# A change to a kernel

A Trainium2 kernel in raw Bass. Each change is traced through the code before it is run; then its result is given, and at the end why.

## The inputs

From the reference program:

~~~python
D_MODEL = 1024
BATCH = 1
SEQ = 512
DEPTH = 1
DEC_BATCH = 8
DEC_SEQ = 1
PAST_LEN = 1024
PAGE_SIZE = 128
GLA_HEADS = 4
GLA_DK = D_MODEL // 2 // GLA_HEADS
GLA_DV = D_MODEL // GLA_HEADS
GLA_QK_W = GLA_HEADS * GLA_DK
GLA_V_W = GLA_HEADS * GLA_DV
GLA_GATE_RANK = 16
GLA_GATE_NORM = 16.0
GLA_CHUNK = 64
ATT_GROUPS = ((128, 1), (512, 4), (2048, 16))
ATT_HEADS_PER_GROUP = 8
ATT_HEAD_DIM = 64
ATT_HEADS = ATT_HEADS_PER_GROUP * len(ATT_GROUPS)
ATT_W = ATT_HEADS * ATT_HEAD_DIM
ATT_OUT_W = ATT_HEADS_PER_GROUP * ATT_HEAD_DIM
ATT_BLOCK = 128
REL_BUCKETS = 32
REL_MAX_DIST = 2048
FFN_HIDDEN = 2816
CONV_W = 3
N_ADA = 6
EPS = 1e-6
SPLIT_SIZES = (GLA_QK_W, GLA_QK_W, GLA_V_W, GLA_V_W, GLA_GATE_RANK, ATT_W, ATT_W, ATT_W, D_MODEL, D_MODEL)
SPLIT_IDX = [int(s) for s in np.cumsum(SPLIT_SIZES)[:-1]]
kernel_name = 'hybrid_gla_dilated_adaln_step'
_drawn_inputs = setup_inputs
def setup_inputs(seed: int = 0) -> dict:
    key = jax.random.key(seed)
    ks = iter(jax.random.split(key, 32))
    def nrm(shape, scale):
        return jax.random.normal(next(ks), shape, jnp.float32) * scale
    in_w = int(sum(SPLIT_SIZES))
    wl = [min(w, PAST_LEN) for w, _ in ATT_GROUPS]
    return {
        'x_prompt': nrm((BATCH, SEQ, D_MODEL), 1.0),
        'x_sample': nrm((DEC_BATCH, DEC_SEQ, D_MODEL), 1.0),
        'state_gla': nrm((DEPTH, DEC_BATCH, GLA_HEADS, GLA_DK, GLA_DV), 0.5),
        'cache_win1': nrm((DEPTH, DEC_BATCH, wl[0], 2, ATT_HEADS_PER_GROUP, ATT_HEAD_DIM), 1.0),
        'cache_win2': nrm((DEPTH, DEC_BATCH, wl[1], 2, ATT_HEADS_PER_GROUP, ATT_HEAD_DIM), 1.0),
        'cache_win3': nrm((DEPTH, DEC_BATCH, wl[2], 2, ATT_HEADS_PER_GROUP, ATT_HEAD_DIM), 1.0),
        'state_conv': nrm((DEPTH, DEC_BATCH, CONV_W - 1, FFN_HIDDEN), 1.0),
        'c_prompt': nrm((BATCH, D_MODEL), 1.0),
        'c_sample': nrm((DEC_BATCH, D_MODEL), 1.0),
        'w_ada': nrm((DEPTH, D_MODEL, N_ADA * D_MODEL), 0.5 * D_MODEL ** -0.5),
        'b_ada': nrm((DEPTH, N_ADA * D_MODEL), 0.02),
        'norm1_g': 1.0 + nrm((DEPTH, D_MODEL), 0.02),
        'w_in': nrm((DEPTH, D_MODEL, in_w), D_MODEL ** -0.5),
        'gla_wg2': nrm((DEPTH, GLA_GATE_RANK, GLA_QK_W), GLA_GATE_RANK ** -0.5),
        'gla_bg': nrm((DEPTH, GLA_QK_W), 0.1),
        'gla_norm_g': 1.0 + nrm((DEPTH, GLA_DV), 0.02),
        'w_branch_a': nrm((DEPTH, GLA_V_W, D_MODEL), GLA_V_W ** -0.5),
        'w_branch_b': nrm((DEPTH, ATT_OUT_W, D_MODEL), ATT_OUT_W ** -0.5),
        'w_out': nrm((DEPTH, D_MODEL, D_MODEL), D_MODEL ** -0.5),
        'rel_bias': nrm((REL_BUCKETS, ATT_HEADS), 0.5),
        'norm2_g': 1.0 + nrm((DEPTH, D_MODEL), 0.02),
        'w_up': nrm((DEPTH, D_MODEL, 2 * FFN_HIDDEN), D_MODEL ** -0.5),
        'conv_w': nrm((DEPTH, CONV_W, FFN_HIDDEN), CONV_W ** -0.5),
        'conv_b': nrm((DEPTH, FFN_HIDDEN), 0.02),
        'w_down': nrm((DEPTH, FFN_HIDDEN, D_MODEL), FFN_HIDDEN ** -0.5),
        'normf_g': 1.0 + nrm((D_MODEL,), 0.02),
    }
def setup_inputs(seed=0):
    import zlib
    import numpy as np
    out = dict(_drawn_inputs(seed))
    spreads = {}
    factors = {'gla_norm_g': 8.0, 'rel_bias': 4.499, 'norm2_g': 2.986, 'conv_b': 8.0, 'normf_g': 2.799}
    for name, (base, spread) in spreads.items():
        noise = np.random.default_rng([zlib.crc32(name.encode()), seed]).standard_normal(out[name].shape)
        drawn = base * np.exp(spread * noise) if base else spread * noise
        out[name] = jnp.asarray(drawn.astype(out[name].dtype))
    for name, factor in factors.items():
        out[name] = (out[name] * factor).astype(out[name].dtype)
    return out
~~~

## The kernel

This version passes the check below. Parts that the changes do not touch are left out, as marked.

~~~python
import concourse.bass as bass
from concourse import mybir
from contextlib import ExitStack
import numpy as np
F32 = mybir.dt.float32
R32 = mybir.dt.float32r
ACT = mybir.ActivationFunctionType
ALU = mybir.AluOpType
AX = mybir.AxisListType
P = 128
D = 1024
KD = D // P
TP = 512
NS = 8
T = TP + NS
HT = T // 2
NC = 1 + NS
GH, GDK, GDV = 4, 128, 256
# ... lines 19 to 21 left out
AH, AE = 8, 64
NG = 3
AG = AH * AE
FH = 2816
KF = FH // P
EPS = 1e-6
UW = 16 * P
NEG = -1e30
BND = AE + 2
BW = 384
SK = P + 1
WIN = (128, 512, 1024)
DIL = (1, 4, 16)
# ... lines 35 to 43 left out
V_N1, V_N2, V_NF, V_GN, V_BA = 0, KD, 2 * KD, 3 * KD, 3 * KD + 2
# ... lines 45 to 54 left out
def stream(w):
    out = []
    def cols(kind, src, c0, m, kt=KD, k0=0):
# ... lines 58 to 61 left out
    def add(names, phase):
# ... lines 63 to 82 left out
    for kind, src, n in (("bb", "w_branch_b", 2), ("ba", "w_branch_a", 4), ("wo", "w_out", 4)):
# ... lines 84 to 112 left out
def program(nc, w, o, con):
# ... lines 114 to 132 left out
    with ctx:
# ... lines 134 to 144 left out
        vec = sb("vec", [P, NV1 + NV2])
# ... lines 146 to 148 left out
        ident, tri, gmask, flip, ones = (cst[:, P * i:P * i + P] for i in range(5))
        AW = 30720
        FX = 2 * KF * T
        FT = FX + KD * T
# ... lines 153 to 162 left out
        ps = ctx.enter_context(nc.psum_tensor("ps", [P, 8, 512], F32))
        def at(off, *shape, parts=P):
            n = int(np.prod(shape))
            assert off + n <= AW, (off, shape)
            v = arena[0:parts, off:off + n]
            if len(shape) == 2:
                v = v.rearrange("p (a b) -> p a b", b=shape[1])
            return v
# ... lines 171 to 174 left out
        def dram(name, *shape):
            return nc.dram_tensor(name, shape, F32, kind="Internal").ap()
        xd = dram("x_feature_major", P, KD * T)
# ... lines 178 to 184 stand in the diff
        tile_read = {"act": sem("tile_read_act"), "dve": sem("tile_read_dve")}
        outs, caches_moved = sem("outs"), sem("caches_moved")
        n_outs = [0]
        S = {}
        def s(name):
            if name not in S:
                S[name] = sem(name)
            return S[name]
        class Chain:
            def __init__(self, name):
                self.sem, self.n = sem(name), 0
            def link(self, eng, ins):
                self.n += 1
                ins.then_inc(self.sem, 1)
                eng.wait_ge(self.sem, self.n)
        dch, ach = Chain("dve_chain"), Chain("act_chain")
# ... lines 201 to 203 left out
        for g in range(NG):
            pieces = 2 if g == 2 else 1
            for b in range(NS):
                n = (WIN[g] - 1) * D // P
                src = w[f"cache_win{g + 1}"][b].rearrange("t n -> (t n)")[D:WIN[g] * D].rearrange("(p n) -> p n", n=n)
                dst = o[f"win{g + 1}_s"][b].rearrange("t n -> (t n)")[0:(WIN[g] - 1) * D].rearrange("(p n) -> p n", n=n)
# ... lines 210 to 236 left out
        def load(sp, slot, sources):
            for block, src in sources:
                k, n = src.shape[1], src.shape[2]
                dst = wraw[:, slot, P * block:P * block + k * n].rearrange("p (k n) -> p k n", k=k)
                sp.dma_start(dst, src).then_inc(w_dma[slot], 16)
        def split_hi(act, v):
# ... lines 243 to 250 left out
            act.activation(whi[:, v % 2, 0:n], wraw[:, u % 2, 0:n], ACT.Copy).then_inc(hi_ready, 1)
# ... lines 252 to 263 left out
        def three_pass(pe, n, slot, blocks, H, L, k0=0, begin=True, end=True):
# ... lines 265 to 290 left out
        def copy_tiles(act, u, dst, m0, between=None):
            x = U[u]
            split_hi(act, x["i"] + 1)
            for m in range(x["mt"]):
# ... lines 295 to 305 left out
                act.activation(halves(to), banks(n), ACT.Copy).then_inc(tile_read["act"], 1)
# ... lines 307 to 346 left out
        def stream_sp(sp, us):
            for u in us:
                issue(sp, u + 3)
                store_spilled(sp, u)
# ... lines 351 to 375 left out
        def ada_turn_dve(dve, a):
            dve.wait_ge(ada_turned, a + 1)
            dve.tensor_tensor(mod[:, 2 * a:2 * a + 2, :],
                              ps[:, 6, 480:480 + 2 * NC].rearrange("p (m c) -> p m c", m=2),
                              vec[:, V_BA + 2 * a:V_BA + 2 * a + 2].unsqueeze(2).to_broadcast([P, 2, NC]),
                              ALU.add).then_inc(ada_read, 1)
        def norm_pe(pe, i, tmp):
            pe.wait_ge(s("sq_added"), (KD - 1) * (i + 1))
            for a in range(2):
                last = pe.matmul(ps[:, 4 + a, 0:HT], ones, tmp["t"][:, a * HT:a * HT + HT], start=True, stop=True)
            last.then_inc(s("sq_summed"), 1)
        def newton(dve, v, y, t, r):
            dch.link(dve, dve.tensor_tensor(t, y, y, ALU.mult))
            dch.link(dve, dve.scalar_tensor_tensor(t, t, -0.5, v, ALU.mult, ALU.mult))
            return dve.scalar_tensor_tensor(r, t, 1.5, y, ALU.add, ALU.mult)
        def square_act(act, i, k, X, tmp):
            if k >= 2:
                act.wait_ge(s("sq_added"), (KD - 1) * i + max(1, k - 2))
            act.activation(tmp["sq"][:, k % 2, :], X[:, k, :], ACT.Square).then_inc(s("sq_ready"), 1)
        def square_dve(dve, i, k, tmp):
            if k < 1:
                return
            dve.wait_ge(s("sq_ready"), KD * i + k + 1)
            if k >= 2:
                dve.wait_ge(s("sq_added"), (KD - 1) * i + k - 1)
            dve.tensor_tensor(tmp["t"], tmp["sq"][:, 0, :] if k == 1 else tmp["t"], tmp["sq"][:, k % 2, :], ALU.add)\
               .then_inc(s("sq_added"), 1)
        def rstd_dve(dve, i, tmp):
            dve.wait_ge(s("sq_summed"), i + 1)
            dve.tensor_scalar(halves(tmp["v"]), ps[:, 4:6, 0:HT], 1.0 / D, EPS, ALU.mult, ALU.add)\
               .then_inc(s("ms_ready"), 1)
            dve.wait_ge(s("rs_ready"), i + 1)
            dch.link(dve, newton(dve, tmp["v"], tmp["y"], tmp["t"], tmp["r"]))
        def norm_act(act, i, tmp):
            act.wait_ge(s("ms_ready"), i + 1)
            ach.link(act, act.activation(tmp["y"], tmp["v"], ACT.Ln))
            act.activation(tmp["y"], tmp["y"], ACT.Exp, scale=-0.5).then_inc(s("rs_ready"), 1)
        def modulate_dve(dve, i, X, tmp, gcol, shift, scale):
# ... lines 414 to 419 left out
            for k in range(KD):
# ... lines 421 to 426 left out
                dve.tensor_tensor(h[:, TP:T], h[:, TP:T], mod[:, shift + k, 1:NC], ALU.add).then_inc(s("h_ready"), 1)
# ... lines 428 to 430 left out
        def modulate_act(act, i, tmp, shift):
            for k in range(KD):
# ... lines 433 to 437 left out
                act.activation(actH[:, k, :], h, ACT.Copy).then_inc(s("h_hi"), 1)
        xT1 = at(0, KD, T)
        xin = at(4160, 4, D)
        n1 = norm_temps(8256)
# ... lines 442 to 448 left out
        with nc.Block() as block:
# ... lines 450 to 473 left out
            def _(act):
                act.wait_ge(s("prep_T"), 1)
                act.activation(sig1, ps[:, 4, 0:NC * KD], ACT.Sigmoid).then_inc(s("c_sig"), 1)
                for k in range(KD):
                    act.wait_ge(s("x_T"), k + 1)
                    act.activation(xT1[:, k, 0:TP], ps[:, k % 4, :], ACT.Copy).then_inc(s("x_evac"), 1)
# ... lines 480 to 490 left out
            def _(dve):
# ... lines 492 to 495 left out
                dve.tensor_copy(vec[:, 0:NV1], ps[:, 6, 0:NV1]).then_inc(s("vec_ready"), 1)
                dve.wait_ge(s("vec_ready"), 1)
                for a in range(8):
# ... lines 499 to 501 left out
                    if a == 3:
                        dve.wait_ge(s("prep_T"), 4)
                        dve.tensor_copy(vec[:, NV1:NV1 + NV2], ps[:, 4, NV1:NV1 + NV2])
# ... lines 505 to 514 stand in the diff
            def _(pe):
                pe.wait_ge(s("early_in"), 128)
                pe.transpose(ps[:, 4, 0:NC * KD], crow, ident[0:NC * KD, 0:NC * KD]).then_inc(s("prep_T"), 1)
                pe.transpose(ps[:, 6, 0:NV1], v1row, ident[0:NV1, 0:NV1]).then_inc(s("prep_T"), 1)
                pe.wait_ge(s("c_silu"), 1)
                for a in range(8):
# ... lines 521 to 534 left out
                    if a == 0:
                        for k in range(KD):
                            last = pe.transpose(ps[:, 5, NS * k:NS * k + NS], xsin[:, P * k:P * k + P], ident[0:NS, 0:NS])
                        last.then_inc(s("prep_T"), 1)
                    if a == 3:
                        pe.wait_ge(s("late_in"), 48)
                        pe.wait_ge(s("x_all"), 1)
                        pe.transpose(ps[:, 4, NV1:NV1 + NV2], v2row, ident[0:NV2, 0:NV2]).then_inc(s("prep_T"), 1)
# ... lines 543 to 549 stand in the diff
        gk, gq, gv = at(0, 4, T), at(2080, 4, T), at(4160, KD, T)
        vtok = at(10400, 4, D)
# ... lines 552 to 556 left out
        ktS, vtS = at(26848, 512, parts=NS), at(27360, D, parts=NS)
# ... lines 558 to 568 left out
        AQKV = [at(4160, 12, T), at(10400, 12, T)]
        def update_bank(c):
            return ps[:, 4 + 2 * (c % 2) + c // 4, GDV * (c // 2 % 2):GDV * (c // 2 % 2) + GDV]
        def phase(name):
            return [u for u, x in enumerate(U) if x.get("phase") == name]
        def logsig_act(act, z, ta, tb, name, i):
            ach.link(act, act.activation(ta, z, ACT.Abs))
            ach.link(act, act.activation(ta, ta, ACT.Exp, scale=-1.0))
            act.activation(tb, ta, ACT.Ln, bias=1.0).then_inc(s(name), 1)
        GLA_IN, GLA = phase("gla_in"), phase("gla")
        DESTS = {"gk": gk, "gq": gq, "gv": gv}
# ... lines 580 to 586 stand in the diff
            if m >= 2:
                pe.wait_ge(s("v_tok"), m - 1)
            pe.wait_ge(tile_read["act"], freed[V_TILE0 + m])
            for t in range(4):
                last = pe.transpose(ps[:, 4 + m % 2, P * t:P * t + P], gv[:, m, P * t:P * t + P], ident)
            last.then_inc(s("v_T"), 1)
        def v_act(act, m):
            act.wait_ge(s("v_T"), m + 1)
            act.activation(vtok[:, :, P * m:P * m + P], ps[:, 4 + m % 2, :].rearrange("p (t i) -> p t i", t=4), ACT.Copy)\
# ... lines 596 to 626 left out
        def gla_pe(pe):
# ... lines 628 to 636 left out
            for h in range(GH):
# ... lines 638 to 678 left out
                pe.wait_ge(s("o_sq"), h + 1)
                for vt in range(2):
# ... lines 681 to 686 stand in the diff
                                 start=True, stop=True)
            last.then_inc(s("z_ready"), 1)
            yield
            def read_out(b):
                pe.wait_ge(s("gs_new"), b + 1)
                for h in range(GH):
# ... lines 693 to 715 left out
        def gla_act(act):
# ... lines 717 to 719 left out
            act.activation(vtS.rearrange("p (a b) -> p a b", a=2), ps[0:NS, 6:8, :], ACT.Copy).then_inc(s("kvs"), 1)
            yield
            for h in range(GH):
# ... lines 723 to 726 left out
                act.activation(X4, X4, ACT.Exp).then_inc(s("e24"), 1)
                act.activation(X5, X1, ACT.Exp).then_inc(s("e5"), 1)
# ... lines 729 to 731 left out
                act.activation(kdtok, ps[:, 6, :], ACT.Copy).then_inc(s("kd_tok"), 1)
# ... lines 733 to 735 left out
                act.activation(oT2[:, 2 * h:2 * h + 2, 0:TP], ps[:, 4:6, :], ACT.Copy)
                act.activation(sq2, ps[:, 4:6, :], ACT.Square).then_inc(s("o_sq"), 1)
                yield
                act.wait_ge(s("o_v"), h + 1)
# ... lines 740 to 745 stand in the diff
            act.activation(ebS.rearrange("p h b -> p (h b)"), gS, ACT.Exp, scale=1.0 / 16).then_inc(s("ebs"), 1)
            yield
# ... lines 748 to 750 left out
            ach.link(act, act.activation(rsT, rsV, ACT.Ln))
            act.activation(rsT, rsT, ACT.Exp, scale=-0.5).then_inc(s("o_rs"), 1)
            yield
        def gla_dve(dve):
            yield
            for h in range(GH):
# ... lines 757 to 783 left out
                for c in range(NCH):
                    add = update_bank(c)
                    if c == 0:
                        ins = dve.tensor_copy(Sall[:, 0, :], add)
                    else:
                        ins = dve.scalar_tensor_tensor(Sall[:, c, :], Sall[:, c - 1, :],
# ... lines 790 to 795 left out
                dve.tensor_scalar(aTm, ps[:, 6, :], 1.0 / GDV, EPS, ALU.mult, ALU.add).then_inc(s("o_v"), 1)
                dve.wait_ge(s("o_rs"), h + 1)
                dch.link(dve, newton(dve, aTm, Bt, X2, X4))
                for vt in range(2):
                    last = dve.scalar_tensor_tensor(oT2[:, 2 * h + vt, 0:TP], oT2[:, 2 * h + vt, 0:TP],
# ... lines 801 to 806 stand in the diff
            dve.tensor_scalar(kmask[:, 0, :], ktS, ident[0:NS, 0:1], None, ALU.mult).then_inc(s("kmask"), 1)
# ... lines 808 to 811 left out
            for b in range(NS):
                dve.wait_ge(s("kv_outer"), b + 1)
                if b + 1 < NS:
                    dve.tensor_scalar(kmask[:, (b + 1) % 2, :], ktS, ident[0:NS, b + 1:b + 2], None, ALU.mult)\
# ... lines 816 to 829 left out
            dve.tensor_scalar(rsV, ps[:, 7, 0:32], 1.0 / GDV, EPS, ALU.mult, ALU.add).then_inc(s("o_v"), 1)
# ... lines 831 to 838 left out
        with nc.Block() as block:
# ... lines 840 to 844 left out
            def _(pool):
# ... lines 846 to 851 left out
                def store_state(b):
                    pool.wait_ge(s("gs_new"), b + 1)
                    pool.dma_start(o["gla_s"][b].rearrange("h p v -> p h v"),
                                   Sring[:, b % 2, :].rearrange("p (h v) -> p h v", h=GH)).then_inc(s(f"gs_out{b % 2}"), 16)
                pool.wait_ge(s("o_done"), GH)
# ... lines 857 to 866 left out
            def _(act):
# ... lines 868 to 871 left out
                act.activation(halves(lrT[0:GR, :]), ps[0:GR, 2 * (x["tile0"] % 2):2 * (x["tile0"] % 2) + 2, 0:HT], ACT.Copy).then_inc(tile_read["act"], 1)
# ... lines 873 to 939 left out
        NK = (P, P, P // 2)
# ... lines 941 to 944 left out
        def cache_rows(g, b, kv):
            v = w[f"cache_win{g + 1}"][b].rearrange("(i c) n -> c i n", c=DIL[g])[0]
            return v[:, AG * kv:AG * kv + AG]
        def bias_sp(sp):
            sp.dma_start(relb[0:32, :], w["rel_bias"]).then_inc(s("relb_in"), 16)
            sp.dma_start(onehot, con["onehot"]).then_inc(s("relb_in"), 16)
            sp.wait_ge(s("bvec_ready"), NG)
            sp.dma_start(bd.rearrange("(g h) n -> h g n", g=NG), bvec).then_inc(s("bias_spilled"), 16)
            sp.wait_ge(s("bias_spilled"), 16)
            for g in range(NG):
                lo, hi = BC[g]
                src = bass.AP(bd.tensor, g * AH * BW, [[1, P], [BW, AH], [1, hi - lo]])
                sp.dma_start(hank[:, :, lo:hi], src).then_inc(s("hank_in"), 16)
        def bias_pe(pe):
            pe.wait_ge(s("relb_in"), 32)
            pe.wait_ge(s("relb_ready"), 1)
            for g in range(NG):
                pe.matmul(ps[0:AH, 4 + g, 0:BW], relb[:, AH * g:AH * g + AH], onehot[:, BW * g:BW * g + BW],
                          start=True, stop=True).then_inc(s("bvec_T"), 1)
                last = pe.matmul(ps[0:NS * AH, 7, SK * g:SK * g + SK], relbS[:, g, :],
                                 onehot[:, NG * BW + SK * g:NG * BW + SK * g + SK], start=True, stop=True)
            last.then_inc(s("sbias_T"), 1)
        def flip_pe(pe, h):
            if h == 0:
                pe.wait_ge(s("hank_in"), 16 * NG)
                pe.wait_ge(s("av_tok"), 4)
# ... lines 971 to 973 left out
        def flip_act(act, h):
            act.wait_ge(s("flipped"), h + 1)
            act.activation(biasT[:, h, :], ps[:, 4 + h % 2, :], ACT.Copy).then_inc(s("bias_ready"), 1)
        def bias_dve(dve):
            dve.memset(relb[32:33, :], 1.0)
            dch.link(dve, dve.memset(sc[:, NG - 1, :], 0.0))
            dve.wait_ge(s("relb_in"), 32)
            for g in range(NG):
                last = dve.tensor_copy(relbS[:, g, :].rearrange("p (b h) -> p b h", h=AH),
                                       relb[:, AH * g:AH * g + AH].unsqueeze(1).to_broadcast([33, NS, AH]))
            last.then_inc(s("relb_ready"), 1)
            for g in range(NG):
                dve.wait_ge(s("bvec_T"), g + 1)
                dve.tensor_copy(bvec[:, g, :], ps[0:AH, 4 + g, 0:BW]).then_inc(s("bvec_ready"), 1)
# ... lines 988 to 998 stand in the diff
                    last = pe.transpose(ps[:, 4 + c % 2, P * m:P * m + P], A[:, 8 + m, rows(g, c)], ident)
# ... lines 1000 to 1003 left out
            for i, c in enumerate(KOUT[g]):
# ... lines 1005 to 1015 left out
            pe.wait_ge(s("av_tok"), 4 * g + 4)
            pe.wait_ge(s("k_tok"), K0[g] + len(KOUT[g]))
            for a in range(3):
                for m in range(4):
                    last = pe.transpose(ps[0:NS, 4 + a, P * m:P * m + P], A[:, 4 * a + m, TP:T], ident)
# ... lines 1021 to 1029 stand in the diff
            for c in KOUT[g]:
                yield
# ... lines 1032 to 1038 left out
            act.wait_ge(s("new_T"), g + 1)
            act.activation(qkS[:, 0:2, :], ps[0:NS, 4:6, :], ACT.Copy)
# ... lines 1041 to 1050 stand in the diff
                dve.wait_ge(s("ak_T"), n + 1)
                if n >= 2:
# ... lines 1053 to 1064 left out
        def heads_tok_sp(sp, g):
            for i, c in enumerate(KOUT[g]):
# ... lines 1067 to 1069 left out
                sp.wait_ge(s("av_tok"), 4 * g + c + 1)
# ... lines 1071 to 1074 left out
            sp.dma_start(o[f"win{g + 1}_s"][:, last, 0:AG], qkS[:, 1, :]).then_inc(outs, 16)
            sp.dma_start(o[f"win{g + 1}_s"][:, last, AG:2 * AG], vnew[:, g, :]).then_inc(outs, 16)
# ... lines 1077 to 1120 left out
        def attend_dve(dve, g):
# ... lines 1122 to 1127 left out
            for j, (c, hs, keys) in enumerate(st):
# ... lines 1129 to 1137 left out
                dve.scalar_tensor_tensor(sv, ps[:, 4 + n % 2, 0:nh * J].rearrange("p (h k) -> p h k", k=J), SCALE,
                                         biasT[:, hs, lo:hi], ALU.mult, ALU.add).then_inc(s("s_read"), 1)
# ... lines 1140 to 1153 left out
        def attend_act(act, g):
            st = steps(g)
            for j in range(len(st) + 1):
                if j < len(st):
# ... lines 1158 to 1162 left out
                    for i in range(nh):
                        b0 = BND * (h0 + 2 * i)
# ... lines 1165 to 1168 left out
                if j >= 1:
# ... lines 1170 to 1176 left out
                    act.activation(PT[:, n % 2, 0:k], ps[:, 6, 0:k], ACT.Copy).then_inc(s("pT_ready"), 1)
                yield
            yield
        def attend_sp(sp, g):
            for c in range(4):
                sp.wait_ge(s("o_read"), 4 * g + c + 1)
                sp.wait_ge(s("p_ready"), J0[g] + (4 if g == 0 else 2) * (c + 1))
                dst = gd[g][P * c:P * c + P, :] if g == 0 else gd[g].rearrange("(i c) n -> c i n", c=4)[c]
                sp.dma_start(dst, bnd[:, c % 2, :]).then_inc(s(f"g_out{c % 2}"), 16)
        def sample_sp(sp, g, samples):
            for b in samples:
# ... lines 1188 to 1190 left out
                sp.dma_start(kring[0:NK[g], b % 2, :], cache_rows(g, b, 0)).then_inc(s(f"kc_in{b % 2}"), 16)
# ... lines 1192 to 1247 left out
        for g in range(NG - 1):
            with nc.Block() as block:
                us, here, there = phase(f"att{g}"), AQKV[g], AQKV[1 - g]
# ... lines 1251 to 1260 stand in the diff
                @block.scalar
                def _(act):
                    stream_act(act, us, there, attention_act(act, g), n_steps)
                @block.vector
                def _(dve):
                    stream_dve(dve, us, attention_dve(dve, g), n_steps)
                @block.tensor
                def _(pe):
                    stream_pe(pe, us, attention_pe(pe, g, here), n_steps)
# ... lines 1270 to 1274 left out
        cmb = at(16640, 2, NG * AH * BND)
# ... lines 1276 to 1279 left out
        VSTEPS = 6
        VB = NG * NS // VSTEPS
        vring = at(4160, 3 * VB, AG)
        JOIN_STEPS = 5 + 2 + 1 + VSTEPS
        def join_pe(pe):
# ... lines 1285 to 1317 left out
            for n in range(NG * NS):
# ... lines 1319 to 1325 stand in the diff
                                     stop=n == NG * NS - 1 and f == 3, skip_group_check=True)
# ... lines 1327 to 1329 left out
        def join_act(act):
            for j in range(5):
                if j < 4:
                    act.wait_ge(s("join_d"), j + 1)
                    act.activation(cw[1], cw[0], ACT.Exp).then_inc(s("join_e"), 1)
# ... lines 1335 to 1341 left out
            act.activation(SS, SS, ACT.Exp, bias=small[0:NR, 0:1], accum_out=small[0:NR, 1:2]).then_inc(s("sm_p"), 1)
# ... lines 1343 to 1345 left out
            for r in range(2):
                q = slice(AE * r, AE * r + AE)
                last = act.activation(b2H[q, 0:4, TP:T],
                                      ps[q, 4, 0:NR].rearrange("p (f b r) -> p f b r", f=4, r=2)[:, :, :, r], ACT.Copy)
            last.then_inc(s("os_hi"), 1)
            yield
        def join_dve(dve):
            d, e, wd, al = cw
            mn, den, rd, _ = cw8
# ... lines 1355 to 1361 stand in the diff
                    dve.tensor_tensor(d, mn.unsqueeze(1).to_broadcast([P, NG, AH]), C[:, :, :, AE], ALU.subtract)\
                       .then_inc(s("join_d"), 1)
                    dve.wait_ge(s("join_e"), c + 1)
                    dch.link(dve, dve.tensor_tensor(wd, e, C[:, :, :, AE + 1], ALU.mult))
                    dch.link(dve, dve.tensor_tensor(den, wd[:, 0, :], wd[:, 1, :], ALU.add))
                    dch.link(dve, dve.tensor_tensor(den, den, wd[:, 2, :], ALU.add))
                    dch.link(dve, dve.reciprocal(rd, den))
                    dch.link(dve, dve.tensor_tensor(al, e, rd.unsqueeze(1).to_broadcast([P, NG, AH]), ALU.mult))
                    for g in range(NG):
                        ins = dve.tensor_tensor(C[:, g, :, 0:AE], C[:, g, :, 0:AE],
# ... lines 1372 to 1377 left out
                    dve.tensor_tensor(ov, ov, C[:, 2, :, 0:AE], ALU.add).then_inc(s("joined"), 1)
# ... lines 1379 to 1414 left out
        with nc.Block() as block:
            g_last = NG - 1
            us, here = phase("att2"), AQKV[g_last % 2]
# ... lines 1418 to 1424 left out
            def _(pool):
# ... lines 1426 to 1428 left out
                attention_pool(pool, g_last)
# ... lines 1430 to 1445 stand in the diff
                load_group_outputs(0)
# ... lines 1447 to 1471 left out
        xT = at(FX, KD, T)
# ... lines 1473 to 1475 left out
        def residual_dve(dve, n, q, gate):
# ... lines 1477 to 1482 left out
            dve.tensor_tensor(xT[:, q, TP:T], xT[:, q, TP:T], gated, ALU.add).then_inc(s("x_new"), 1)
# ... lines 1484 to 1511 left out
        with nc.Block() as block:
# ... lines 1513 to 1516 left out
            def _(pool):
                for r, q in enumerate(RAW):
# ... lines 1519 to 1525 left out
                    if r == 16:
                        pool.dma_start(xT.rearrange("p k t -> p (k t)"), xd).then_inc(s("x_back"), 16)
            @block.scalar
            def _(act):
                def gate(q):
                    act.wait_ge(s("a2_f"), q + 1)
                    act.activation(a2H[:, q, :], f4[:, q % 4, :], ACT.Copy).then_inc(s("a2_hi"), 1)
                for j, u in enumerate(G["bb"]):
                    split_hi(act, U[u]["i"] + 1)
                    for m in range(4):
# ... lines 1536 to 1541 left out
                        act.activation(halves(yb[:, q, :]), banks(n), ACT.Copy).then_inc(tile_read["act"], 1)
                gate(KD - 1)
                for j, u in enumerate(G["ba"]):
                    split_hi(act, U[u]["i"] + 1)
                    for m in range(2):
# ... lines 1547 to 1549 left out
                        if q >= 1:
                            act.wait_ge(s("mixed"), q)
                            act.activation(actH[:, q - 1, :], ya[:, q - 1, :], ACT.Copy).then_inc(s("mix_hi"), 1)
                act.wait_ge(s("mixed"), KD)
                act.activation(actH[:, KD - 1, :], ya[:, KD - 1, :], ACT.Copy).then_inc(s("mix_hi"), 1)
# ... lines 1555 to 1561 left out
            def _(dve):
# ... lines 1563 to 1587 left out
                for j, u in enumerate(G["ba"]):
                    split_lo(dve, U[u]["i"] + 1)
                    for m in range(2):
# ... lines 1591 to 1601 left out
                        dve.tensor_tensor(ya[:, q, :], ya[:, q, :], yb[:, q, :], ALU.add).then_inc(s("mixed"), 1)
# ... lines 1603 to 1620 left out
            def _(pe):
# ... lines 1622 to 1627 left out
                for j, u in enumerate(G["wo"]):
# ... lines 1629 to 1631 left out
                norm_pe(pe, 1, n2)
        abuf = at(FT, 2, T + 2)
# ... lines 1634 to 1641 stand in the diff
        td0 = U[dn0]["tile0"]
        FA, FD = freed[t0], freed[t0 + 1]
        with nc.Block() as block:
            @block.sync
            def _(sp):
# ... lines 1647 to 1651 left out
                with sp.Fori(0, KD) as m:
                    for half in range(2):
# ... lines 1654 to 1666 stand in the diff
                def store(u, col):
                    pool.wait_ge(s("tail_tok"), u + 1)
                    pool.dma_start(o["conv_p"][:, col], ast[0:2, store.slot, :]).then_inc(s(f"conv_out{store.slot}"), 16)
                    pool.dma_start(o["conv_s"][:, 1, col], ast[2:NS + 2, store.slot, :])\
                        .then_inc(s(f"conv_out{store.slot}"), 16)
                with pool.Fori(0, KF // 2) as i:
                    for d in range(2):
                        store.slot = d
# ... lines 1675 to 1678 left out
            def _(act):
                def unit(i, d, first):
# ... lines 1681 to 1683 left out
                    act.activation(whi[:, vn % 2, :], wraw[:, (up0 + 1 + d) % 2, :], ACT.Copy).then_inc(hi_ready, 1)
# ... lines 1685 to 1688 left out
                    act.activation(halves(abuf[:, d, 2:T + 2]), banks(t0), ACT.Copy).then_inc(tile_read["act"], 1)
# ... lines 1690 to 1700 left out
                for m in range(KD):
# ... lines 1702 to 1704 left out
                    if m >= 1:
                        act.wait_ge(s("x_new"), KD + m)
                        if m == 1:
                            act.wait_ge(s("conv_out0"), 32 * (KF // 2))
                            act.wait_ge(s("conv_out1"), 32 * (KF // 2))
# ... lines 1710 to 1726 stand in the diff
                conv = sem("conv_chain")
                one = lambda c, j: vec[:, bass.ds(c + j, 1)]
                def unit(i, d, first):
                    vn = v0 + 1 + d
# ... lines 1731 to 1742 left out
                    dve.tensor_scalar(acc[:, TP:T], carried[:, :, 0], wj[0], cb, ALU.mult, ALU.add).then_inc(conv, 1)
# ... lines 1744 to 1748 left out
                    dve.scalar_tensor_tensor(acc, ab[:, 2:T + 2], wj[2], acc, ALU.mult, ALU.add).then_inc(s("conv_done"), 1)
# ... lines 1750 to 1754 left out
                    dve.wait_ge(s("g_hi"), f + 1)
                    dve.tensor_tensor(gL[:, bass.ds(f, 1), :].rearrange("p a t -> p (a t)"), acc,
# ... lines 1757 to 1762 stand in the diff
                        dve.wait_ge(s(f"conv_out{d}"), 32 * i)
                    dve.tensor_copy(ast[:, d, :], ps[0:NS + 2, 6 + d, 0:P]).then_inc(s("tail_tok"), 1)
# ... lines 1765 to 1776 left out
                for m in range(KD):
                    for half in range(2):
                        split_lo(dve, vd0 + 2 * m + half + 1)
                    n = td0 + m
# ... lines 1781 to 1791 stand in the diff
                    f = 2 * i + d
# ... lines 1793 to 1805 left out
                def tail(i, d, first):
# ... lines 1807 to 1809 left out
                    pe.transpose(ps[0:NS + 2, 6 + d, 0:P], abuf[:, d, TP:T + 2], ident).then_inc(s("tail_T"), 1)
# ... lines 1811 to 1813 left out
                with pe.Fori(1, KF // 2) as i:
# ... lines 1815 to 1817 left out
                    pe.transpose(ps[0:NS + 2, 7, 0:P], abuf[:, 1, TP:T + 2], ident).then_inc(s("tail_T"), 1)
# ... lines 1819 to 1822 left out
                pe.transpose(ps[0:NS + 2, 7, 0:P], abuf[:, 1, TP:T + 2], ident).then_inc(s("tail_T"), 1)
# ... lines 1824 to 1835 left out
                    down(m, 0, True)
# ... lines 1837 to 1854 stand in the diff
    return np.where(dist < 16, dist, np.minimum(large, 31)).astype(np.int32)
# ... lines 1856 to 1912 left out
~~~

## The check

Each version is built for the chip and then run in the instruction-level simulator with its race detector on. The run must end, and the outputs must be finite and agree with the reference within bounds. A version can fail by a data race, a semaphore race, a deadlock, NaN or inf, wrong values, a read of memory that it has not written, or a refusal by the build. The simulator fills memory that was never written with NaN and refuses most reads of bytes that still belong to an earlier tile. The race detector takes semaphore waits and drains, with what follows from them, as order. Queue order serves between TensorE's matmuls and transposes, except in the row-tile case below; on another engine it does not order a compute instruction's write after an earlier compute instruction's read, whatever the distance. It also counts as data races, when nothing orders them, two engines on one PSUM bank and 32-partition quadrant, reads included; two matmuls from different row tiles of one tiling mode into one bank and quadrant; and two Pool instructions in which different Q7 cores both read or both write the same 16 partitions, the cores being counted from each operand's start partition. A wait on an engine's compute instruction covers its earlier compute instructions. Most reads of SBUF or PSUM bytes last written under another tensor's name are refused, padding included.

## Change 1, to the kernel above

~~~diff
--- before.py
+++ after.py
@@ -178,7 +178,7 @@
         rawd = dram("raw_gates", P, 3 * KD * T)
         od = dram("gla_out", P, KD * T)
         bd = dram("bias_by_distance", NG * AH, BW)
-        gd = [dram(f"group_out{g}", TP, AH * BND) for g in range(NG)]
+        gd = dram("group_out", NG, TP, AH * BND)
         w_dma = [sem("w_dma0"), sem("w_dma1")]
         hi_ready, lo_ready, pass_done = sem("hi_ready"), sem("lo_ready"), sem("pass_done")
         ada_done, ada_tok, ada_turned, ada_read = (sem(n) for n in ("ada_done", "ada_tok", "ada_turned", "ada_read"))
@@ -505,10 +505,11 @@
                         dve.wait_ge(s("prep_T"), 5)
                         dve.tensor_copy(stT[:, :, :], ps[:, 5, 0:KF * 16].rearrange("p (k b) -> p k b", b=16))\
                            .then_inc(s("vec_ready"), 1)
-                    if a == 5:
+                    if a == 4:
                         for k in range(KD):
                             square_dve(dve, 0, k, n1)
-                rstd_dve(dve, 0, n1)
+                    if a == 6:
+                        rstd_dve(dve, 0, n1)
                 ada_turn_dve(dve, 7)
                 split_lo(dve, 0)
             @block.tensor
@@ -543,7 +544,7 @@
                         for k in range(KF):
                             last = pe.transpose(ps[:, 5, 16 * k:16 * k + 16], csrow[:, P * k:P * k + P], ident[0:16, 0:16])
                         last.then_inc(s("prep_T"), 1)
-                    if a == 6:
+                    if a == 5:
                         pe.wait_ge(s("vec_ready"), 2)
                         norm_pe(pe, 0, n1)
                 ada_turn_pe(pe, 7, ada1)
@@ -580,7 +581,7 @@
         V_TILE0 = U[U_V[0]]["tile0"]
         V_LAG = 19
         IN_STEPS = 4 * len(GLA_IN)
-        GLA_STEPS = 1 + 7 * GH + 1 + NS + 2
+        GLA_STEPS = 1 + 7 * GH + 2 + NS + 2
         def v_pe(pe, m):
             if m == 0:
                 pe.wait_ge(s("g_ready"), 4)
@@ -681,6 +682,7 @@
                     last = pe.matmul(ps[:, 6, :], ones, sq2[:, vt, :], start=vt == 0, stop=vt == 1)
                 last.then_inc(s("o_summed"), 1)
                 yield
+            yield
             pe.wait_ge(s("o_done"), GH)
             for h in range(GH):
                 last = pe.matmul(ps[:, 4, NS * h:NS * h + NS], wg2[:, GDK * h:GDK * h + GDK], lrT[0:GR + 1, TP:T],
@@ -740,6 +742,7 @@
                 ach.link(act, act.activation(Bt, aTm, ACT.Ln))
                 act.activation(Bt, Bt, ACT.Exp, scale=-0.5).then_inc(s("o_rs"), 1)
                 yield
+            yield
             act.wait_ge(s("z_ready"), 5)
             logsig_act(act, ps[:, 4, 0:32], gS, rsS, "ln_ready", 0)
             act.wait_ge(s("g_ready"), 5)
@@ -801,6 +804,7 @@
                                                     vec[:, V_GN + vt:V_GN + vt + 1], X4, ALU.mult, ALU.mult)
                 last.then_inc(s("o_done"), 1)
                 yield
+            yield
             dve.wait_ge(s("o_done"), GH)
             dve.tensor_scalar(qS, gq[:, :, TP:T], QSC, None, ALU.mult)
             dve.wait_ge(s("kvs"), 1)
@@ -988,11 +992,12 @@
             dve.wait_ge(s("sbias_T"), 1)
             dve.tensor_copy(sbias.rearrange("p g n -> p (g n)"), ps[0:NS * AH, 7, 0:NG * SK]).then_inc(s("sbias"), 1)
         def heads_tok_pe(pe, g, A):
-            if g == 0:
-                bias_pe(pe)
-                yield
-                pe.wait_ge(s("bvec_ready"), NG)
             for c in range(4):
+                if g == 0 and c == 2:
+                    pe.wait_ge(s("av_tok"), 2)
+                    bias_pe(pe)
+                    yield
+                    pe.wait_ge(s("bvec_ready"), NG)
                 if c >= 2:
                     pe.wait_ge(s("av_tok"), 4 * g + c - 1)
                 for m in range(4):
@@ -1021,9 +1026,9 @@
             last.then_inc(s("new_T"), 1)
             yield
         def heads_tok_act(act, g):
-            if g == 0:
-                yield
             for c in range(4):
+                if g == 0 and c == 2:
+                    yield
                 act.wait_ge(s("av_T"), 4 * g + c + 1)
                 act.activation(avt[:, c, :], ps[:, 4 + c % 2, :], ACT.Copy).then_inc(s("av_tok"), 1)
                 yield
@@ -1041,10 +1046,10 @@
             act.activation(vnew[:, g, :], ps[0:NS, 6, :], ACT.Copy).then_inc(s("new_tok"), 1)
             yield
         def heads_tok_dve(dve, g):
-            if g == 0:
-                bias_dve(dve)
-                yield
             for c in range(4):
+                if g == 0 and c == 2:
+                    bias_dve(dve)
+                    yield
                 yield
             for i in range(len(KOUT[g])):
                 n = K0[g] + i
@@ -1251,10 +1256,11 @@
                 n_steps = attention_steps(g)
                 @block.sync
                 def _(sp):
+                    stream_sp(sp, us[:1])
                     if g == 0:
                         sp.wait_ge(s("o_all"), 1)
                         sp.dma_start(od, oT2.rearrange("p k t -> p (k t)")).then_inc(s("o_spilled"), 16)
-                    stream_sp(sp, us)
+                    stream_sp(sp, us[1:])
                 @block.gpsimd
                 def _(pool):
                     attention_pool(pool, g)
@@ -1319,7 +1325,7 @@
                 g, b = n // NS, n % NS
                 k = NK[g]
                 if n % VB == 0:
-                    pe.wait_ge(s(f"vc_in{n // VB % 3}"), 16 * VB * (n // VB // 3 + 1))
+                    pe.wait_ge(s(f"vc_in{n // VB % 3}"), 16 * (n // VB // 3 + 1))
                 for f in range(4):
                     last = pe.matmul(ps[:, 4, 16 * f + 2 * b:16 * f + 2 * b + 2], vring[0:k, n % (3 * VB), P * f:P * f + P],
                                      pT[0:k, g, AH * b + 2 * f:AH * b + 2 * f + 2], start=False,
@@ -1355,7 +1361,7 @@
             for j in range(5):
                 if j < 4:
                     c = j
-                    dve.wait_ge(s(f"cmb_in{c % 2}"), 48 * (c // 2 + 1))
+                    dve.wait_ge(s(f"cmb_in{c % 2}"), 16 * (c // 2 + 1))
                     C = cmb[:, c % 2, :].rearrange("p (g h f) -> p g h f", g=NG, f=BND)
                     dch.link(dve, dve.tensor_tensor(mn, C[:, 0, :, AE], C[:, 1, :, AE], ALU.min))
                     dch.link(dve, dve.tensor_tensor(mn, mn, C[:, 2, :, AE], ALU.min))
@@ -1430,16 +1436,15 @@
                 def load_values(i):
                     if i >= 3:
                         pool.wait_ge(s("vc_used"), VB * (i - 2))
-                    for n in range(VB * i, VB * i + VB):
-                        g, b = n // NS, n % NS
-                        pool.dma_start(vring[0:NK[g], n % (3 * VB), :], cache_rows(g, b, 1))\
-                            .then_inc(s(f"vc_in{i % 3}"), 16)
+                    g, b = VB * i // NS, VB * i % NS
+                    src = w[f"cache_win{g + 1}"].rearrange("b (i c) n -> c i b n", c=DIL[g])[0][:, b:b + VB, AG:2 * AG]
+                    slot = VB * (i % 3)
+                    pool.dma_start(vring[0:NK[g], slot:slot + VB, :], src).then_inc(s(f"vc_in{i % 3}"), 16)
                 def load_group_outputs(c):
                     if c >= 2:
                         pool.wait_ge(s("joined"), c - 1)
-                    for g in range(NG):
-                        pool.dma_start(cmb[:, c % 2, AH * BND * g:AH * BND * (g + 1)],
-                                       gd[g].rearrange("(i c) n -> c i n", c=4)[c]).then_inc(s(f"cmb_in{c % 2}"), 16)
+                    pool.dma_start(cmb[:, c % 2, :].rearrange("p (g n) -> p g n", g=NG),
+                                   gd.rearrange("g (i c) n -> c i g n", c=4)[c]).then_inc(s(f"cmb_in{c % 2}"), 16)
                 half = NS // 2
                 sample_sp(pool, g_last, range(half))
                 pool.wait_ge(s("s_read"), J0[g_last] + len(steps(g_last)))
@@ -1634,8 +1639,10 @@
         acc, sg5 = at(FT + 1044, T), at(FT + 1564, T)
         ast = at(FT + 2084, 2, P, parts=NS + 2)
         n3 = norm_temps(FT, modulated=False)
-        yst = at(4160, 2, D)
-        ysst = at(6208, D, parts=NS)
+        yst = at(0, 4, D)
+        ysst = at(4 * D, D, parts=NS)
+        tok = {k: at(FT + 6 * T + 8 * i + 8, 5) for i, k in enumerate("vytr")}
+        YB = (4, 6, 0, 2, 4)
         up0, dn0 = G["up"][0], G["dn"][0]
         v0, vd0 = U[up0]["i"], U[dn0]["i"]
         p0, t0 = U[up0]["pass0"], U[up0]["tile0"]
@@ -1654,13 +1661,12 @@
                         u = dn0 + half
                         sp.wait_ge(lo_ready, vd0 - 1 + half + 2 * m)
                         load(sp, u % 2, down_sources(w, half, P * m))
-                for t in range(4):
-                    sp.wait_ge(s("y_tok"), t + 1)
-                    sp.dma_start(o["y_prompt"][P * t:P * t + P, :], yst[:, t % 2, :]).then_inc(s(f"y_out{t % 2}"), 16)
-                sp.wait_ge(s("y_tok"), 5)
-                sp.dma_start(o["y_sample"], ysst).then_inc(s("y_out0"), 16)
-                sp.wait_ge(s("y_out0"), 48)
-                sp.wait_ge(s("y_out1"), 32)
+                for n in range(4):
+                    sp.wait_ge(s("y_tok_dve" if n % 2 else "y_tok"), n // 2 + 1)
+                    sp.dma_start(o["y_prompt"][P * n:P * n + P, :], yst[:, n, :]).then_inc(s("y_out"), 16)
+                sp.wait_ge(s("y_tok"), 3)
+                sp.dma_start(o["y_sample"], ysst).then_inc(s("y_out"), 16)
+                sp.wait_ge(s("y_out"), 80)
                 sp.wait_ge(outs, n_outs[0])
             @block.gpsimd
             def _(pool):
@@ -1710,17 +1716,18 @@
                         square_act(act, 2, m - 1, xT, n3)
                 act.wait_ge(s("x_new"), 2 * KD)
                 square_act(act, 2, KD - 1, xT, n3)
-                norm_act(act, 2, n3)
-                for t in range(4):
-                    act.wait_ge(s("y_T"), t + 1)
-                    if t >= 2:
-                        act.wait_ge(s(f"y_out{t % 2}"), 16)
-                    act.activation(yst[:, t % 2, :].rearrange("p (a b) -> p a b", a=2),
-                                   ps[:, 2 * (t % 2):2 * (t % 2) + 2, :], ACT.Copy).then_inc(s("y_tok"), 1)
+                act.wait_ge(s("ms_ready"), 3)
+                ach.link(act, act.activation(tok["y"], tok["v"], ACT.Ln))
+                act.activation(tok["y"], tok["y"], ACT.Exp, scale=-0.5).then_inc(s("rs_ready"), 1)
+                act.wait_ge(s("y_ready"), 1)
+                for n in (0, 2, 4):
+                    act.wait_ge(s("y_T"), n + 1)
+                    parts, b0 = (P if n < 4 else NS), YB[n]
+                    dst = yst[:, n, :] if n < 4 else ysst
+                    act.activation(dst.rearrange("p (a b) -> p a b", a=2), ps[0:parts, b0:b0 + 2, :], ACT.Identity,
+                                   scale=tok["r"][0:parts, n:n + 1]).then_inc(s("y_tok"), 1)
                 act.wait_ge(caches_moved, 16 * len(moves))
                 assert n_moved[0] == len(moves)
-                act.wait_ge(s("y_T"), 5)
-                act.activation(ysst.rearrange("p (a b) -> p a b", a=2), ps[0:NS, 4:6, :], ACT.Copy).then_inc(s("y_tok"), 1)
             @block.vector
             def _(dve):
                 dch.link(dve, dve.memset(abuf[:, :, 0:2], 0.0))
@@ -1757,6 +1764,10 @@
                                       gH[:, bass.ds(f, 1), :].rearrange("p a t -> p (a t)").bitcast(F32), ALU.subtract)\
                        .then_inc(s("g_lo"), 1)
                 modulate_dve(dve, 1, xT, n2, V_N2, 3 * KD, 4 * KD)
+                def gain(k):
+                    dve.wait_ge(s("sq_ready"), 2 * KD + k + 1)
+                    dve.tensor_scalar(xT[:, k, :], xT[:, k, :], vec[:, V_NF + k:V_NF + k + 1], None, ALU.mult)\
+                       .then_inc(s("gained"), 1)
                 def tail(i, d, first):
                     dve.wait_ge(s("tail_T"), 2 * i + d + 1)
                     if not first:
@@ -1781,11 +1792,19 @@
                     dve.wait_ge(pass_done, passes[n])
                     residual_dve(dve, n, m, 5 * KD)
                     square_dve(dve, 2, m - 1, n3)
+                    if m >= 1:
+                        gain(m - 1)
                 square_dve(dve, 2, KD - 1, n3)
-                rstd_dve(dve, 2, n3)
-                for k in range(KD):
-                    dve.scalar_tensor_tensor(xT[:, k, :], xT[:, k, :], vec[:, V_NF + k:V_NF + k + 1], n3["r"],
-                                             ALU.mult, ALU.mult).then_inc(s("y_ready"), 1)
+                gain(KD - 1)
+                dve.wait_ge(s("sq_summed"), 3)
+                dve.tensor_scalar(tok["v"], ps[:, 3, 0:5], 1.0 / D, EPS, ALU.mult, ALU.add).then_inc(s("ms_ready"), 1)
+                dve.wait_ge(s("rs_ready"), 3)
+                newton(dve, tok["v"], tok["y"], tok["t"], tok["r"]).then_inc(s("y_ready"), 1)
+                dve.wait_ge(s("y_ready"), 1)
+                for n in (1, 3):
+                    dve.wait_ge(s("y_T"), n + 1)
+                    dve.tensor_scalar(yst[:, n, :].rearrange("p (a b) -> p a b", a=2), ps[:, YB[n]:YB[n] + 2, :],
+                                      tok["r"][:, n:n + 1], None, ALU.mult).then_inc(s("y_tok_dve"), 1)
             @block.tensor
             def _(pe):
                 def unit(i, d, first):
@@ -1837,18 +1856,27 @@
                 with pe.Fori(0, KD // 2 - 1) as i:
                     for m in range(2):
                         down(2 + m, i, False)
-                norm_pe(pe, 2, n3)
-                pe.wait_ge(s("y_ready"), KD)
-                for t in range(4):
-                    if t >= 2:
-                        pe.wait_ge(s("y_tok"), t - 1)
-                    for k in range(KD):
-                        last = pe.transpose(ps[:, 2 * (t % 2) + k // 4, P * (k % 4):P * (k % 4) + P],
-                                            xT[:, k, P * t:P * t + P], ident)
-                    last.then_inc(s("y_T"), 1)
-                for k in range(KD):
-                    last = pe.transpose(ps[0:NS, 4 + k // 4, P * (k % 4):P * (k % 4) + P], xT[:, k, TP:T], ident)
-                last.then_inc(s("y_T"), 1)
+                def turn(n, tiles):
+                    m = P if n < 4 else NS
+                    for k in tiles:
+                        last = pe.transpose(ps[0:m, YB[n] + k // 4, P * (k % 4):P * (k % 4) + P],
+                                            xT[:, k, P * n:P * n + m], ident)
+                    return last
+                pe.wait_ge(s("gained"), KD - 1)
+                for n in range(3):
+                    turn(n, range(KD - 1))
+                pe.wait_ge(s("sq_added"), 3 * (KD - 1))
+                for n in range(5):
+                    m = P if n < 4 else NS
+                    last = pe.matmul(ps[0:m, 3, n:n + 1], n3["t"][:, P * n:P * n + m], ones[:, 0:1], start=True, stop=True)
+                last.then_inc(s("sq_summed"), 1)
+                pe.wait_ge(s("gained"), KD)
+                for n in range(3):
+                    turn(n, [KD - 1]).then_inc(s("y_T"), 1)
+                pe.wait_ge(s("ms_ready"), 3)
+                turn(3, range(KD)).then_inc(s("y_T"), 1)
+                pe.wait_ge(s("y_tok"), 1)
+                turn(4, range(KD)).then_inc(s("y_T"), 1)
 def bucket(dist):
     d = np.maximum(dist, 1).astype(np.float32)
     large = 16 + (np.log(d / 16) / np.log(2048 / 16) * 16).astype(np.int32)
~~~

### Trace

1. The hunks in order.
- `gd` becomes one DRAM tensor [3, 512, 528].
- Prologue: DVE squares move from a==5 to a==4, `rstd_dve` moves into a==6, and PE `norm_pe` moves from a==6 to a==5 (banks 4, 5).
- `GLA_STEPS` grows by 1, with one extra `yield` each in gla_pe, gla_act and gla_dve.
- The bias work moves from before c==0 to c==2 (banks 4 to 7).
- SP handles `us[:1]` before the `od` spill.
- `vc_in` and `cmb_in` waits drop to 16 per load, with one DMA per load.
- The tail gets new `yst`, `ysst`, `tok` and `YB`, semaphores `gained`, `y_tok_dve` and `y_out`, in-place gain, transposes before the norm, and per-token sums in bank 3.

2. `gd[g]` still gives [512, 528] in `attend_sp`. The combined load `"g (i c) n -> c i g n"` indexed by c gives [128, 3, 528]. The `cmb` slot holds 3*8*66 = 1584 = 3*528, in the same g-major order. One DMA adds 16, so c = 0, 1, 2, 3 waits for 16, 16, 32, 32. Slot reuse still waits for `joined` c-1. The counts agree.

3. `load_values`: VB = 24//6 = 4. For i=0, g=0 and b=0; for i=3, g=1 and b=4, slot 0; for i=5, g=2 and b=4, slot 8. The source is [128, 4, 512], or [64, 4, 512] for g=2, against `vring[0:NK[g], slot:slot+4, :]`. Columns AG:2AG match `cache_rows(..., 1)`. PE at n=12 waits `vc_in0` >= 16*(3//3+1) = 32, the second load. It closes.

4. Prologue: could PE overwrite banks 4 and 5 too early at a==5? Their transposes belong to a==3, and `vec_ready` 2 follows DVE's copies of both. `norm_pe` waits `sq_added` 7, which DVE supplies at a==4. DVE at a==6 then needs `sq_summed` 1 and `rs_ready` 1. ACT's squares and `norm_act` stand in left-out lines, so a cycle through ACT cannot be decided; nothing printed makes one.

5. GLA yields: each of the three generators gains one, after its head loop and before the sample part, and the step total gains one. Work stays aligned, and the `o_done` GH wait still follows.

6. Bias at c==2: do bias matmuls hit banks 4 and 5 while ACT copies c=0 and c=1? `pe.wait_ge(s("av_tok"), 2)` holds them until both copies end. The c=2 transpose then waits `bvec_ready` 3, so DVE has read banks 4 to 6. DVE and ACT yield at the same place. `bias_dve` needs `relb_in` and PE, and PE needs only ACT, so no cycle shows.

7. SP order in the attention block: `stream_sp(sp, us[:1])` issues unit u+3 and may store a spill before `od` is written. A cycle would need an `o_spilled` wait ahead of the splits of unit u+1. Those lines are left out; `copy_tiles` splits at its start.

8. Tail, in-place gain: does it destroy x before ACT squares it? `gain(k)` waits `sq_ready` 16+k+1, the increment of that very square. For k=0 this is 17, and for k=7 it is 24. ACT waited on `x_new` after the residual write, so DVE's own read after write is ordered through ACT too.

9. Tail, banks: `gained` 7 is `gain(6)`, issued in m=7 after `residual_dve` for m=7, so the down tiles in banks 0 to 3 have been read. `turn` 0, 1, 2 uses banks 4-5, 6-7 and 0-1. The sums go to bank 3. DVE reads bank 3 and increments `ms_ready` to 3, which PE awaits before turn 3 in banks 2-3. Turn 4 reuses 4-5 after `y_tok` 1, ACT's read of n=0. No two engines meet in a bank. The Trainium skill's PSUM page says that `first_mm` clears bits and not data, so the seven transposed tiles survive the eighth.

10. Counts: `y_T` is 1, 2, 3 for n=0 to 2, then 4 and 5. `y_tok` is 1, 2, 3 for n=0, 2, 4. `y_tok_dve` is 1, 2 for n=1, 3. SP waits match, and 5*16 = 80. `sq_added` 21 = 3*7 and `sq_summed` 3 agree. `yst` (0 to 4096) and `ysst` (4096 to 5120) replace gH bytes only after every down matmul, through `y_T`. `tok` begins at 27040+3120+8 = 30168 and ends at 30197, below 30720.

11. Who writes what DVE reads in `ps[:, 3, 0:5]`? Columns 0 to 3 come from matmuls with m=128. Column 4 comes from `ps[0:m, 3, n:n+1]` with n=4 and m=8, so only partitions 0 to 7 receive a sum. The read covers 128 partitions. Is column 4 of partitions 8 to 127 unwritten? No: the down tiles fill `ps[:, 2:4, 0:HT]` on alternate tiles, and bank 3 column 4 keeps the down product of token 260+4 for those features.

12. What follows from that stale value? It is a signed projection, negative on about half of 120 partitions. `tok["v"]` = stale/1024 + 1e-6 is then negative wherever stale is below about -0.001. ACT runs `act.activation(tok["y"], tok["v"], ACT.Ln)` on all 128 by 5 entries. The logarithm of a negative number is NaN, Exp keeps it, and `newton` carries it into `tok["r"]`. The only use of column 4 is `tok["r"][0:parts, 4:5]` with parts = 8, all valid, so the outputs stay finite.

13. Numbers in the used entries: sum over partitions of the accumulated squares per token, divided by D, then rsqrt with a Newton step. Gain before transpose commutes with the per-token scale. `ACT.Identity` with a [P,1] scale and DVE `tensor_scalar` with a [P,1] pointer are legal on PSUM input. Values agree.

14. Weighing: no race, bank conflict or count error is found in the printed tail. The riskiest access is the 128-partition read of bank 3 column 4. It produces NaN in `tok["y"]` on every schedule, although no output takes it. Whether this counts rests on the check objecting to NaN on the way, not only in outputs. The forecast leans to that, with a pass close behind; left-out ACT lines of the prologue are a smaller doubt.

Verdict before the run: it produces NaN or inf (chance of passing: 45 in 100).

### Result

The version produced NaN or inf.

~~~text
NonfiniteError: dt.float32@arena_set+30168:[[30720, 128], [1, 5]]_acted has 72 nan elements, 11.25%
~~~

## Trying a fix

Step 12 found this fault: offset 30168 is `tok["v"]`, the input of the `ACT.Ln` activation, and 72 of its 128 * 5 results are NaN. A repair can give column 4 positive values on partitions 8 to 127, where no sum exists.

~~~diff
--- before.py
+++ after.py
@@ -1798,5 +1798,8 @@
                 gain(KD - 1)
                 dve.wait_ge(s("sq_summed"), 3)
-                dve.tensor_scalar(tok["v"], ps[:, 3, 0:5], 1.0 / D, EPS, ALU.mult, ALU.add).then_inc(s("ms_ready"), 1)
+                dch.link(dve, dve.memset(tok["v"][:, 4:5], 1.0))
+                dve.tensor_scalar(tok["v"][:, 0:4], ps[:, 3, 0:4], 1.0 / D, EPS, ALU.mult, ALU.add)
+                dve.tensor_scalar(tok["v"][0:NS, 4:5], ps[0:NS, 3, 4:5], 1.0 / D, EPS, ALU.mult, ALU.add)\
+                   .then_inc(s("ms_ready"), 1)
                 dve.wait_ge(s("rs_ready"), 3)
                 newton(dve, tok["v"], tok["y"], tok["t"], tok["r"]).then_inc(s("y_ready"), 1)
~~~

Every entry of `tok["v"]` is now 1.0 or a real mean square plus EPS, so Ln, Exp and `newton` stay finite. The chain link orders the memset before the eight-partition overwrite. `ms_ready` still rises once, on the last read of bank 3, and covers the earlier writes. No space is added. The remaining risk is a second fault that the NaN stop hid, in the final transposes or output copies, whose waits and counts agree as printed. Chance of passing: 88 in 100.

The patched version passed the check.

The pass confirms that the column 4 entries of `tok["v"]` computed from leftovers in bank 3 caused the stop, and that no second fault showed behind it under this check; the patched version was not run on a chip. The patch cures the fault: leftovers no longer reach `Ln`, and the five-column design stays. It changes only lanes that no output reads, so by the code the outputs are those of the unpatched change. Positive values on those lanes are one repair, not the only one: column 4 could also be computed on its eight partitions alone in every later op. It gives up the single DVE read of bank 3, and puts the memset and its chain wait between `sq_summed` and `ms_ready`.

## Why change 1 failed

The rule that decides the case comes from the message: the simulator rejects a non-finite activation result even if no output uses it. Before the change `norm_pe` multiplied by `ones` as a full 128-column stationary operand, so each token's sum stood on all 128 partitions and `rstd_dve` read no leftover.

By the code only the checker objects: `scale=tok["r"][0:parts, n:n+1]` uses column 4 with parts = 8, DVE uses columns 1 and 3, and the Trainium skill's VectorE page makes each partition lane independent.

The trace in hindsight. The forecast was right. Steps 11 and 12 decided it, and the estimate "about half of 120 partitions" fits the 72 NaNs. The result settles the doubt in step 14: a NaN on unused lanes counts. Steps 4 and 7 rested on left-out ACT and split lines. Step 4 also says that the transposes into banks 4 and 5 belong to `a == 3`, which is false: `crow` goes into bank 4 before the loop and `xsin` into bank 5 at `a == 0`, and the reads of both stand partly in left-out lines. Step 6 is false where it says that PE needs only ACT: `bias_pe` also waits for `relb_in`, from GpSimd, and for `relb_ready`, from `bias_dve`. DVE gives `relb_ready` before it waits for `bvec_T`, so these two make no cycle; where GpSimd calls `bias_sp` is left out. Step 10 took the placement of gH from left-out lines, and step 11 the layout that makes the leftover a down product of token 264. The patched version's pass, with those parts unchanged, shows no fault there under this check.

To carry over. When a change packs a partial-partition result, such as 8 sample tokens, beside full 128-partition columns, compare the partitions written with those read by each later op, and check whether leftover values give a finite result in each later activation, such as `Ln`, even where no output uses them.
